# A change to a kernel

A Trainium2 kernel in raw Bass. Each change is traced through the code before it is run; then its result is given, and at the end why.

## The inputs

From the reference program:

~~~python
D_MODEL = 1024
BATCH = 1
SEQ = 256
DEPTH = 1
N_MIXERS = 2
D_RNN = 1280
LRU_BLOCKS = 16
LRU_BLOCK_W = D_RNN // LRU_BLOCKS
CONV_W = 4
LRU_C = 8.0
N_HEADS = 16
N_KV_HEADS = 4
HEAD_DIM = 64
GROUP = N_HEADS // N_KV_HEADS
WINDOW = 128
ATT_BLOCK = WINDOW
Q_DIM = N_HEADS * HEAD_DIM
KV_DIM = N_KV_HEADS * HEAD_DIM
QKV_DIM = Q_DIM + 2 * KV_DIM
N_GROUPS = 4
EXPERTS_PER_GROUP = 8
N_EXPERTS = N_GROUPS * EXPERTS_PER_GROUP
TOP_K = 2
D_EXPERT = 512
MOE_BLOCK = 128
ALPHA = (2 * DEPTH) ** 0.25
BETA = (8 * DEPTH) ** -0.25
LN_EPS = 1e-5
N_REC_LAYERS = (DEPTH + N_MIXERS - 1) // N_MIXERS
N_ATT_LAYERS = DEPTH // N_MIXERS
DEPTH_2 = 2
ALPHA_2 = (2 * DEPTH_2) ** 0.25
BETA_2 = (8 * DEPTH_2) ** -0.25
N_A = (DEPTH_2 + 1) // 2
N_B = DEPTH_2 // 2
D_FF = 2816
ML_HEADS = 4
ML_DQK = D_MODEL // (2 * ML_HEADS)
ML_DV = D_MODEL // ML_HEADS
ML_QK = ML_HEADS * ML_DQK
ML_PROJ = 2 * ML_QK + 2 * D_MODEL + 4 * ML_HEADS
CHUNK = 64
N_Q_HEADS = D_MODEL // HEAD_DIM
BLOCK = 128
def setup_inputs(seed=0):
    out = dict(first_inputs(seed))
    for name, value in second_inputs(seed + 1).items():
        if name != "x":
            out[name + "_2"] = value
    return out
def setup_inputs(seed=0):
    import zlib
    import numpy as np
    out = dict(_drawn_inputs(seed))
    spreads = {}
    factors = {'rec_conv_b': 2.821,
     'rec_b_r': 34.006,
     'rec_b_i': 26.102,
     'moe_b_group': 4.853,
     'moe_b_expert': 4.93,
     'ml_norm_g_2': 26.488,
     'at_sink_2': 31.648}
    for name, (base, spread) in spreads.items():
        noise = np.random.default_rng([zlib.crc32(name.encode()), seed]).standard_normal(out[name].shape)
        drawn = base * np.exp(spread * noise) if base else spread * noise
        out[name] = __import__('jax').numpy.asarray(drawn.astype(out[name].dtype))
    for name, factor in factors.items():
        out[name] = (out[name] * factor).astype(out[name].dtype)
    return out
~~~

## The kernel

This version passes the check below. Parts that the changes do not touch are left out, as marked.

~~~python
from contextlib import ExitStack
import numpy as np
import concourse.bass as bass
from concourse import mybir
F32 = mybir.dt.float32
F32R = mybir.dt.float32r
I32 = mybir.dt.int32
U32 = mybir.dt.uint32
ALU = mybir.AluOpType
ACT = mybir.ActivationFunctionType
AX_X = mybir.AxisListType.X
P = 128
T = 256
TT = T // P
D = 1024
KT = D // P
HALF = 512
D_RNN, NB, BW, CONV = 1280, 16, 80, 4
CH = D_RNN // P
GROUPS = CH // 2
PERIOD = int(np.lcm(BW, P)) // P
def gate_tiles():
    tiles, col = [], 0
    for c in range(PERIOD):
        lo, hi, row = c * P, c * P + P, [(c, 0, P)]
# ... lines 26 to 35 left out
GATE_TILES, GATE_COLS = gate_tiles()
ALPHA = 2.0 ** 0.25
EPS = 1e-5
NG, EPG, NE, FE = 4, 8, 32, 512
C = 64
SLOTS = 2 * T
BLOCKS = T // C
BROWS = NE * 2 * C
ALPHA_2 = 4.0 ** 0.25
FF, FSTEP = 2816, 256
NSTEP = FF // FSTEP
MLH, DQK, DV = 4, 128, 256
NH, HD, NKV = 16, 64, 4
WINDOW = 128
NEG = -1e30
UNIT = 2048
RING = 12
N_LN = 8
SPLIT_NORMS = (1, 3, 4, 6)
class Own:
    def __init__(self, eng, sem):
        self.eng, self.sem, self.n = eng, sem, 0
    def did(self, ins):
        ins.then_inc(self.sem, 1)
        self.n += 1
        return self.n
    def then(self, ins):
        self.eng.wait_ge(self.sem, self.did(ins))
def build(nc, A, out, dbg=None, stages=99):
    ctx = ExitStack()
    with ctx:
        def sb(name, shape, dt=F32):
            return ctx.enter_context(nc.sbuf_tensor(name, shape, dt))
        def sem(name):
            return ctx.enter_context(nc.semaphore(name))
        ring = sb("ring", [P, RING, UNIT])
        arena_at = nc.sbuf_base
        arena = sb("arena", [P, 6 * UNIT])
        split = [[nc.alloc_sbuf_tensor_at(f"split_{kind}_{part}", [P, UNIT], F32R,
                                          offset=arena_at + (2 * j + i) * UNIT * 4)
                  for i, part in enumerate(("hi", "lo"))] for j, kind in enumerate("gud")]
# ... lines 77 to 100 left out
        stats = sb("stats", [P, 2, 2, 6])
# ... lines 102 to 107 left out
        bank = [ctx.enter_context(nc.psum_tensor(f"bank{i}", [P, HALF], F32)) for i in range(8)]
        landed = [sem(f"landed{i}") for i in range(RING)]
        s_x, s_misc, s_gbrow, s_out = sem("s_x"), sem("s_misc"), sem("s_gbrow"), sem("s_out")
        consts, own_dve, own_pool = sem("consts"), sem("own_dve"), sem("own_pool")
        arena_v = lambda a, n: arena[:, a:a + n]
        unit = lambda n: ring[:, n % RING, :]
# ... lines 114 to 118 left out
        UR = 3 * GROUPS
        UA = 2 * RING
        UM = 6 * NE
        def unit_view(n, k):
            return unit(n).rearrange("p (k n) -> p k n", k=k)
        recA_used = sem("recA_used")
        if True:
# ... lines 126 to 130 left out
            G = g_ln
# ... lines 132 to 154 left out
            RT = work
# ... lines 156 to 159 left out
            def rt(a, *shape):
                n = int(np.prod(shape))
                v = RT[:, a:a + n]
                if len(shape) == 2:
                    return v.rearrange("p (a b) -> p a b", b=shape[1])
                if len(shape) == 3:
                    return v.rearrange("p (a b c) -> p a b c", b=shape[1], c=shape[2])
                return v
# ... lines 168 to 189 left out
            NXT = [None]
            rel = {}
            def sync_program(sp):
# ... lines 193 to 209 left out
                if stages >= 2:
# ... lines 211 to 225 left out
                    def first_free(slot):
                        if slot >= UR - RING:
                            sp.wait_ge(recA_used, slot + 1)
                            sp.sem_inc(landed[slot], 16)
                        elif slot < UR - RING - 1:
                            sp.wait_ge(recA_used, RING + slot + 1)
                        else:
                            sp.wait_ge(G["ln_in"], TT)
                    for p in range(2):
                        expert_loads(p, p, lambda j, p=p: first_free(6 * p + j))
                    with sp.Fori(1, NE // 2) as it:
                        for p in range(2):
                            def free(j, p=p):
                                if j < 4:
                                    sp.wait_ge(mo["ha"] if j < 2 else mo["hb"], 2 * it + p - 1)
                                else:
                                    sp.wait_ge(mo["y"], 2 * it + p - 1)
# ... lines 243 to 268 left out
            FIRST = UA + UM
# ... lines 270 to 284 left out
            def add_columns(name, w, c, used, n):
                for j in range(2):
                    at_unit[name, n + j] = FIRST + len(units)
                    units.append((4, w[:, 4 * j:4 * j + 4, c * 512:(c + 1) * 512], used))
                return n + 2
            def add_rows(name, w, m, n, L):
                for j in range(4):
                    at_unit[name, n + j] = FIRST + len(units)
                    units.append((2, w[:, 2 * j:2 * j + 2, :], (mx_used, 3 * m + j + 1) if j < 3 else (G["ln_in"], 2 * L + 2)))
# ... lines 294 to 305 left out
            def unit_used(n):
                if n < FIRST:
                    e, j = (n - UA) // 6, (n - UA) % 6
                    return (mo["ha"] if j < 2 else mo["hb"] if j < 4 else mo["y"]), e + 1
                return units[n - FIRST][2]
            def later_loads(sp):
                last = {3: at_unit["f", 0] + 33, 4: at_unit["f", 1], 5: at_unit["f", 2], 6: at_unit["f", 2] + 33,
                        7: at_unit["f", 3], 99: FIRST + len(units)}.get(stages, FIRST)
                for n in range(FIRST, last):
                    k, src, _ = units[n - FIRST]
                    sp.wait_ge(*unit_used(n - RING))
                    sp.dma_start(unit_view(n, k), src).then_inc(landed[n % RING], 16)
            def here(eng, n):
                eng.wait_ge(landed[n % RING], 16 * (n // RING + 1))
            DONE = [G["ln_tok"], 2 * min(stages, N_LN)]
            ov = {n: sem("ov_" + n) for n in ("load", "xe", "h", "silu", "hm", "tr", "hT", "y", "ysb", "sel", "comb")}
            def each_overflow(eng):
                with eng.Fori(1, BLOCKS) as b:
                    with eng.Fori(0, NE) as e:
                        yield (b - 1) * NE + e, b, e
            def overflow_loads(sp):
                sp.wait_ge(mo["y"], NE)
                for n, b, e in each_overflow(sp):
                    sp.wait_ge(ov["y"], n + 1)
                    for j in range(6):
                        w = (w1, w3)[j % 2] if j < 4 else w2
                        k0, kn = (4 * (j // 2), 4) if j < 4 else (2 * (j - 4), 2)
                        src = w[bass.ds(e, 1), :, k0:k0 + kn, :].rearrange("e p k f -> (e p) k f")
                        sp.dma_start(unit_view(j, kn), src).then_inc(ov["load"], 16)
            def pool_program(pool):
# ... lines 336 to 367 left out
                pool.dma_start(route_w[:, :, NG:], A["moe_w_expert"][0].rearrange("(k p) n -> p k n", p=P)).then_inc(s_route, 16)
                pool.dma_start(route_b[:, 0:NG], A["moe_b_group"][0:1, :].partition_broadcast(P) if False else A["moe_b_group"].broadcast_to((P, NG))).then_inc(s_route, 16)
                pool.dma_start(route_b[:, NG:], A["moe_b_expert"].broadcast_to((P, NE))).then_inc(s_route, 16)
                pool.dma_start(gate_w[:], A["ml_w_in_2"][0].rearrange("(k p) n -> p k n", p=P)[:, :, 3072:3088]).then_inc(ml["param"], 16)
# ... lines 372 to 408 left out
            def norm_dve(dve, own, L, alpha):
# ... lines 410 to 424 left out
                nc.vector.tensor_scalar(x_tok[:, 1, 0:HALF], x_tok[:, 1, 0:HALF], mean_var[:, 1, 0:1], rstd[:, 1:2],
                                        ALU.subtract, ALU.mult).then_inc(G["ln_hat_dve"], 1)
                if L < N_LN - 1:
                    norm_evac_dve(dve, L)
            def norm_evac_dve(dve, L):
# ... lines 430 to 436 left out
                if L in SPLIT_NORMS:
                    n = SPLIT_NORMS.index(L)
                    for b in range(4):
                        dve.wait_ge(G["ln_hi"], 4 * n + b + 1)
                        nc.vector.tensor_tensor(x_lo[:, 2 * b:2 * b + 2, :], xT[:, 2 * b:2 * b + 2, :],
                                                x_hi[:, 2 * b:2 * b + 2, :].bitcast(F32), ALU.subtract).then_inc(G["ln_lo"], 1)
            def norm_act(act, L):
                for t in range(TT):
                    act.wait_ge(G["ln_shift"], 2 * L + t + 1)
                    v = x_tok[:, t, t * HALF:]
                    nc.scalar.activation(v, v, ACT.Identity, scale=rstd[:, t:t + 1], bias=shift[:, t:t + 1]) \
                        .then_inc(G["ln_hat_act"], 1)
            def norm_evac_act(act, L):
# ... lines 450 to 457 left out
                if L in SPLIT_NORMS:
                    for b in range(4):
                        s = G["ln_evac_dve"] if b % 2 else G["ln_evac_act"]
                        act.wait_ge(s, 2 * L + b // 2 + 1)
                        nc.scalar.activation(x_hi[:, 2 * b:2 * b + 2, :], xT[:, 2 * b:2 * b + 2, :], ACT.Copy).then_inc(G["ln_hi"], 1)
            def norm_pe(pe, L):
                for t in range(TT):
                    for k in range(KT):
                        if k == 0 and t == 1:
                            pe.wait_ge(G["ln_hat_dve"], L + 1)
                        elif k == t * KT // 2:
                            pe.wait_ge(G["ln_hat_act"], 2 * L + t + 1)
                        i = nc.tensor.transpose(bank[4 + k // 2][:, (k % 2) * T + t * P:(k % 2) * T + t * P + P],
                                                x_tok[:, t, k * P:(k + 1) * P], ident[:])
                        if t == TT - 1 and k % 2:
                            i.then_inc(G["ln_tr"], 1)
            def xT_ready(pe, L):
                pe.wait_ge(G["ln_evac_act"], 2 * (L + 1))
                pe.wait_ge(G["ln_evac_dve"], 2 * (L + 1))
# ... lines 477 to 479 left out
            GCH = ((0, 512), (512, 768))
# ... lines 481 to 489 left out
            GATE_PIECES = 2 * len(pieces)
            def columns(n, o):
                for b in range(2):
                    for k in range(KT):
                        i = nc.tensor.matmul(o[:, b * T:(b + 1) * T], unit_view(n, KT)[:, k, b * P:(b + 1) * P],
                                             xT[:, k, :], start=(k == 0), stop=(k == KT - 1))
                i.then_inc(recA_used, 1)
# ... lines 497 to 563 left out
            def rec_act(act):
                for b in (0, 2):
                    act.wait_ge(s_xT0, b + 1)
                    nc.scalar.activation(xT[:, 2 * b:2 * b + 2, :], bank[b][:].rearrange("p (a t) -> p a t", a=2), ACT.Copy).then_inc(s_xT0b, 1)
                for g in range(GROUPS):
                    act.wait_ge(recA_used, g + 1)
# ... lines 570 to 573 left out
                for g in range(GROUPS + 2):
                    if g < GROUPS:
# ... lines 576 to 580 left out
                        nc.scalar.activation(xp[g % 2][:, :, CONV - 1:], bank[(GROUPS + g) % 2][:].rearrange("p (b t) -> p b t", b=2),
                                             ACT.Copy).then_inc(r["x_sb"], 1)
                    if g >= 2:
                        q = g - 2
# ... lines 585 to 669 left out
            def moe_pe(pe):
# ... lines 671 to 699 left out
                def hidden(e, p, count):
                    pe.wait_ge(mo["xe"], e + 1)
                    for k in range(KT):
                        for j in range(2):
                            n = 6 * p + 2 * (k // 4) + j
                            if k % 4 == 0:
                                pe.wait_ge(landed[n], count)
                            i = nc.tensor.matmul(bank[4 + p][64 * j:64 * j + 64, :], xe[p][:, k, :], unit_view(n, 4)[:, k % 4, :],
                                                 start=(k == 0), stop=(k == KT - 1))
                        if k % 4 == 3:
                            i.then_inc(mo["ha"] if k < 4 else mo["hb"], 1)
                def down(e, p, count):
                    pe.wait_ge(mo["hT"], e + 1)
                    for k in range(4):
                        n = 6 * p + 4 + k // 2
                        if k % 2 == 0:
                            pe.wait_ge(landed[n], count)
                        for j in range(2):
                            i = nc.tensor.matmul(bank[6][64 * j:64 * j + 64, :], hT_e[p][:, k, :],
                                                 unit_view(n, 2)[:, k % 2, j * HALF:(j + 1) * HALF], start=(k == 0), stop=(k == 3))
                    i.then_inc(mo["y"], 1)
                def turn(e, p):
                    pe.wait_ge(mo["h"], e + 1)
                    for k in range(4):
                        i = nc.tensor.transpose(bank[7][:, k * P:(k + 1) * P], h_e[:, k * P:(k + 1) * P], ident[:])
                    i.then_inc(mo["tr"], 1)
                def combine(e, p, first=False, last=False):
                    pe.wait_ge(mo["ysb"], e + 1)
                    pe.wait_ge(mo["sel"], e + 1)
                    for t in range(TT):
                        for j in range(2):
                            i = nc.tensor.matmul(bank[2 * t + j][:], pick_e[p][64 * j:64 * j + 64, t * P:(t + 1) * P],
                                                 y_e[p][64 * j:64 * j + 64, :], start=first, stop=last, skip_group_check=True)
                        if last:
                            i.then_inc(G["ln_in"], 1)
                    if not last:
                        i.then_inc(mo["comb"], 1)
# ... lines 737 to 784 left out
            def moe_dve(dve, own):
# ... lines 786 to 798 left out
                def first_max(dst, values, vmax, n):
                    for t in range(TT):
                        own.did(nc.vector.scalar_tensor_tensor(out=dst[:, t, :], in0=values[:, t, :], scalar=vmax[:, t:t + 1],
                                                               in1=i_8m[:, 0:n], op0=ALU.is_ge, op1=ALU.mult))
                    dve.wait_ge(own_dve, own.n)
                    th(nc.vector.tensor_reduce(v_m, dst, AX_X, ALU.min))
                    for t in range(TT):
                        own.did(nc.vector.tensor_scalar(dst[:, t, :], dst[:, t, :], v_m[:, t:t + 1], None, ALU.is_equal))
                    dve.wait_ge(own_dve, own.n)
# ... lines 808 to 818 left out
                first_max(oh[1], e_c, v_v2, EPG)
                nc.vector.tensor_tensor(v_ed, v_v2, v_v1, ALU.subtract).then_inc(mo["e2"], 1)
                for kk in range(2):
                    for t in range(TT):
# ... lines 823 to 878 left out
                def select(e, p, b, s1, s):
                    at_e = place[:, b, e:e + 1] if isinstance(e, int) else place[:, b, bass.ds(e, 1)]
                    nc.vector.scalar_tensor_tensor(out=pick_e[p], in0=rows_b[:, 0, :], scalar=at_e, in1=rows_b[:, 2, :],
                                                   op0=ALU.is_equal, op1=ALU.mult).then_inc(s1, 1)
                    nc.vector.scalar_tensor_tensor(out=sel_tmp, in0=rows_b[:, 1, :], scalar=at_e, in1=rows_b[:, 3, :],
                                                   op0=ALU.is_equal, op1=ALU.mult).then_inc(s1, 1)
                def select_sum(p, s):
                    nc.vector.tensor_tensor(pick_e[p], pick_e[p], sel_tmp, ALU.add).then_inc(s, 1)
                def expert(e, p, first=False):
                    if not first:
                        dve.wait_ge(mo["comb"], e - 1)
                    select(e, p, 0, own_sel, None)
                    dve.wait_ge(own_sel, 2 * e + 2)
                    select_sum(p, mo["sel"])
                    dve.wait_ge(mo["silu"], e + 1)
                    nc.vector.tensor_tensor(h_e[64:128, :], sil_e[64:128, :], bank[4 + p][64:128, :], ALU.mult).then_inc(mo["h"], 1)
                    dve.wait_ge(mo["tr"], e + 1)
                    nc.vector.tensor_copy(hT_e[p], bank[7][:].rearrange("p (k c) -> p k c", k=4)[:, :, C:]).then_inc(mo["hT"], 1)
# ... lines 897 to 919 left out
            def moe_act(act):
# ... lines 921 to 928 left out
                def gate(e, p):
                    act.wait_ge(mo["hb"], e + 1)
                    nc.scalar.activation(sil_e[64:128, :], bank[4 + p][0:64, :], ACT.Silu).then_inc(mo["silu"], 1)
                def keep(e, p, first=False):
                    act.wait_ge(mo["y"], e + 1)
                    if not first:
                        act.wait_ge(mo["comb"], e - 1)
                    nc.scalar.activation(y_e[p], bank[6][:], ACT.Copy).then_inc(mo["ysb"], 1)
                gate(0, 0)
                gate(1, 1)
# ... lines 939 to 949 left out
                with act.If(over > C):
                    act.wait_ge(mo["comb"], NE - 1)
                    for n, b, e in each_overflow(act):
# ... lines 953 to 955 left out
                        act.wait_ge(ov["comb"], n + 1)
                        nc.scalar.activation(y_e[0], bank[6][:], ACT.Copy).then_inc(ov["ysb"], 1)
            def moe_pool(pool, own):
                pool.wait_ge(mo["start"], 1)
                pool.wait_ge(mo["gath_ev"], KT)
                def pick(e, p):
                    at = pool.value_load(start_i[0:1, bass.ds(e, 1)] if not isinstance(e, int) else start_i[0:1, e:e + 1],
                                         min_val=0, max_val=SLOTS)
                    nc.gpsimd.tensor_copy(xe[p], xs[:, :, bass.ds(at, C)]).then_inc(mo["xe"], 1)
# ... lines 965 to 971 left out
                with pool.If(over > C):
                    pool.wait_ge(mo["hb"], NE)
                    for n, b, e in each_overflow(pool):
                        pool.wait_ge(ov["h"], n + 1)
                        at = pool.value_load(start_i[0:1, bass.ds(e, 1)], min_val=0, max_val=SLOTS)
                        nc.gpsimd.tensor_copy(xe[0], xs[:, :, bass.ds(at + C * b, C)]).then_inc(ov["xe"], 1)
            pairs = ((0, 0), (0, 1), (1, 0))
            xp_ = (x_hi, x_lo)
            hp_ = (h_hi, h_lo)
            def split_act(act, f, kind, s_):
                n = at_unit["f", f, kind, s_]
                here(act, n)
                if NSTEP * f + s_ > 0:
                    act.wait_ge(f_mm[kind], NSTEP * f + s_)
                nc.scalar.activation(split[kind][0][:], unit(n), ACT.Copy).then_inc(f_hi[kind], 1)
            def split_dve(dve, f, kind, s_):
                n = at_unit["f", f, kind, s_]
                dve.wait_ge(f_hi[kind], NSTEP * f + s_ + 1)
                nc.vector.tensor_tensor(split[kind][1][:], unit(n), split[kind][0][:].bitcast(F32), ALU.subtract) \
                    .then_inc(f_lo[kind], 1)
            def ffn_first_act(act, f):
                split_act(act, f, 0, 0)
                split_act(act, f, 1, 0)
            def ffn_first_dve(dve, f):
                split_dve(dve, f, 0, 0)
                split_dve(dve, f, 1, 0)
            def ffn_act(act, f):
                for s_ in range(NSTEP):
                    c = NSTEP * f + s_
                    act.wait_ge(f_mm[0], c + 1)
                    if c:
                        act.wait_ge(f_h, c)
                    nc.scalar.activation(silu, bank[4 + 2 * (s_ % 2)][:].rearrange("p (a t) -> p a t", a=2),
                                         ACT.Silu).then_inc(f_silu, 1)
                    if s_ < NSTEP - 1:
                        split_act(act, f, 0, s_ + 1)
                    act.wait_ge(f_h, c + 1)
                    nc.scalar.activation(h_hi[:, s_ % 2], h_raw, ACT.Copy).then_inc(f_hhi, 1)
                    if s_ < NSTEP - 1:
                        split_act(act, f, 1, s_ + 1)
                    split_act(act, f, 2, s_)
            def ffn_dve(dve, f):
                for s_ in range(NSTEP):
                    c = NSTEP * f + s_
                    if s_ < NSTEP - 1:
                        split_dve(dve, f, 0, s_ + 1)
                    dve.wait_ge(f_silu, c + 1)
                    dve.wait_ge(f_mm[1], c + 1)
                    if c:
                        dve.wait_ge(f_hhi, c)
                        dve.wait_ge(f_hlo, c)
                    nc.vector.scalar_tensor_tensor(out=h_raw, in0=silu, scalar=0.5,
                                                   in1=bank[5 + 2 * (s_ % 2)][:].rearrange("p (a t) -> p a t", a=2),
                                                   op0=ALU.mult, op1=ALU.mult).then_inc(f_h, 1)
                    dve.wait_ge(f_hhi, c + 1)
                    nc.vector.tensor_tensor(h_lo[:, s_ % 2], h_raw, h_hi[:, s_ % 2].bitcast(F32), ALU.subtract).then_inc(f_hlo, 1)
                    if s_ < NSTEP - 1:
                        split_dve(dve, f, 1, s_ + 1)
                    split_dve(dve, f, 2, s_)
            def ffn_pe(pe, f, L):
                n_split = SPLIT_NORMS.index(L)
                def up(kind, s_, c):
                    pe.wait_ge(f_lo[kind], c + 1)
                    for m in range(2):
                        for k in range(KT):
                            if s_ == 0 and kind == 0 and m == 0 and k % 2 == 0:
                                pe.wait_ge(G["ln_lo"], 4 * n_split + k // 2 + 1)
                            for j, (a, b) in enumerate(pairs):
                                w = split[kind][a][:, k * FSTEP + m * P:k * FSTEP + (m + 1) * P]
                                i = nc.tensor.matmul(bank[4 + 2 * (s_ % 2) + kind][:, m * T:(m + 1) * T], w, xp_[b][:, k, :],
                                                     start=(k == 0 and j == 0), stop=(k == KT - 1 and j == 2))
                    i.then_inc(f_mm[kind], 1)
                def down(s_, c, first=False, last=False):
                    pe.wait_ge(f_hlo, c + 1)
                    pe.wait_ge(f_lo[2], c + 1)
                    for t in range(TT):
                        for k in range(2):
                            for j, (a, b) in enumerate(pairs):
                                for hf in range(2):
                                    w = split[2][b][:, k * D + hf * HALF:k * D + (hf + 1) * HALF]
                                    i = nc.tensor.matmul(bank[2 * t + hf][:], hp_[a][:, s_ % 2, k, t * P:(t + 1) * P], w,
                                                         start=(first and k == 0 and j == 0), stop=(last and k == 1 and j == 2))
                        if last:
                            i.then_inc(G["ln_in"], 1)
                    if not last:
                        i.then_inc(f_mm[2], 1)
                base = NSTEP * f
                for s_ in range(3):
                    up(0, s_, base + s_)
                    up(1, s_, base + s_)
                    if s_:
                        down(s_ - 1, base + s_ - 1, first=(s_ == 1))
                with pe.Fori(0, (NSTEP - 3) // 2) as it:
                    for q in range(2):
                        c = base + 3 + 2 * it + q
                        up(0, 3 + q, c)
                        up(1, 3 + q, c)
                        down(2 + q, c - 1)
                down(NSTEP - 1, base + NSTEP - 1, last=True)
                pe.sem_inc(f_mm[2], 1)
            gate_w = sb("ml_gate_w", [P, KT, 16])
            gate_b = sb("ml_gate_b", [P, 16])
            sink = sb("at_sink", [P, NH])
            MS = sb("ml_small", [P, 192])
            mask = x_parts[:, 0:768].rearrange("p (d c) -> p d c", d=2)
            q_T = arena[:, 0:1024].rearrange("p (h t) -> p h t", h=MLH)
            k_T = arena[:, 1024:2048].rearrange("p (h t) -> p h t", h=MLH)
            v_tok = arena[:, 2048:4096].rearrange("p (t d) -> p t d", t=TT)
            o_t = arena[:, 4096:6144].rearrange("p (t d) -> p t d", t=TT)
            Wb = [arena[:, 6144 + i * 1024:7168 + i * 1024].rearrange("p (t d s) -> p t d s", t=TT, d=2) for i in range(2)]
            diag = arena[:, 6144:8192].rearrange("p (t c j) -> p t c j", t=TT, c=8)
            p_tot = [arena[:, 8192 + i * 512:8704 + i * 512].rearrange("p (t s) -> p t s", t=TT) for i in range(2)]
            p_T = [arena[:, 9216 + i * 512:9728 + i * 512].rearrange("p (s j) -> p s j", s=TT) for i in range(2)]
            y_T = arena[:, 10240:12288].rearrange("p (k t) -> p k t", k=KT)
            h_tok = xT[:].rearrange("p k t -> p (k t)").rearrange("p (t d) -> p t d", t=TT)
            B_bank = (6, 7, 0, 1)
            def ms(a, *shape):
                n = int(np.prod(shape))
                v = MS[:, a:a + n]
                return v.rearrange("p (a b) -> p a b", b=shape[1]) if len(shape) == 2 else \
                    v.rearrange("p (a b c) -> p a b c", b=shape[1], c=shape[2]) if len(shape) == 3 else v
# ... lines 1093 to 1103 left out
            AS = sb("at_small", [P, 192])
# ... lines 1105 to 1110 left out
            ML_U = lambda n: at_unit["ml", n]
            def ml_pe(pe):
# ... lines 1113 to 1119 left out
                def heads(u0, banks, s):
                    for j in range(2):
                        here(pe, ML_U(u0 + j))
                    for h in range(MLH):
                        for k in range(KT):
                            w = unit_view(ML_U(u0 + k // 4), 4)[:, k % 4, h * P:(h + 1) * P]
                            i = nc.tensor.matmul(bank[banks[h // 2]][:, (h % 2) * T:(h % 2) * T + T], w, xT[:, k, :],
                                                 start=(k == 0), stop=(k == KT - 1))
                        if h % 2:
                            i.then_inc(s, 1)
                def rows(u0, banks, s, free):
                    for hf in range(2):
                        for j in range(2):
                            here(pe, ML_U(u0 + 2 * hf + j))
                        for t in range(TT):
                            if free and free[2 * hf + t]:
                                pe.wait_ge(*free[2 * hf + t])
                            for k in range(KT):
                                w = unit_view(ML_U(u0 + 2 * hf + k // 4), 4)[:, k % 4, :]
                                i = nc.tensor.matmul(bank[banks[2 * hf + t]][:], xT[:, k, t * P:(t + 1) * P], w,
                                                     start=(k == 0), stop=(k == KT - 1))
                            i.then_inc(s, 1)
                heads(0, (1, 2), ml["q"])
                pe.wait_ge(ml["logf"], 1)
                for d in range(2):
                    for t in range(TT):
                        o = bank[0][:, 64 + t * 8 + d * 4:68 + t * 8 + d * 4]
                        m = upper if d == 0 else lower
                        other = t != d
                        i = nc.tensor.matmul(o, m[:], logf[:, t, d, :], start=True, stop=not other)
# ... lines 1150 to 1156 left out
                pe.wait_ge(ml["vs"], 4)
                for h in range(MLH):
                    for d in range(2):
                        for t in range(TT):
# ... lines 1161 to 1164 left out
                def scores(h):
                    for t in range(TT):
                        i = nc.tensor.matmul(bank[2 + h % 2][:, t * T:(t + 1) * T], q_T[:, h, t * P:(t + 1) * P], k_T[:, h, :],
                                             start=True, stop=True)
                    i.then_inc(ml["s"], 1)
                scores(0)
                for h in range(MLH):
                    if h + 1 < MLH:
                        scores(h + 1)
                    pe.wait_ge(ml["p"], h + 1)
                    for s_ in range(TT):
                        for t in range(TT):
                            i = nc.tensor.transpose(bank[4][:, s_ * T + t * P:s_ * T + t * P + P],
                                                    p_tot[h % 2][:, t, s_ * P:(s_ + 1) * P], ident[:])
                    i.then_inc(ml["tr"], 1)
                    pe.wait_ge(ml["pt"], h + 1)
                    if h:
                        pe.wait_ge(ml["h3"], h)
                    for t in range(TT):
                        for s_ in range(TT):
                            i = nc.tensor.matmul(bank[5][:, t * T:(t + 1) * T], p_T[h % 2][:, s_, t * P:(t + 1) * P],
                                                 v_tok[:, s_, h * DV:(h + 1) * DV], start=(s_ == 0), stop=(s_ == 1))
                    i.then_inc(ml["h"], 1)
                pe.wait_ge(ml["y"], MLH)
                branch_out(pe, h_tok, "ml", 12, 0)
            def branch_out(pe, rows, name, u0, m):
                for k in range(KT):
                    for t in range(TT):
                        i = nc.tensor.transpose(bank[4 + k // 2][:, (k % 2) * T + t * P:(k % 2) * T + t * P + P],
                                                rows[:, t, k * P:(k + 1) * P], ident[:])
                    if k % 2:
                        i.then_inc(mx_tr, 1)
                yT_ = y_T if name == "ml" else y_Ta
                for u in range(4):
                    here(pe, at_unit[name, u0 + u])
                    pe.wait_ge(mx_dve if u % 2 else mx_act, 2 * m + u // 2 + 1)
                    w = unit_view(at_unit[name, u0 + u], 2)
                    for k in range(2):
                        for t in range(TT):
                            for hf in range(2):
                                i = nc.tensor.matmul(bank[2 * t + hf][:], yT_[:, 2 * u + k, t * P:(t + 1) * P],
                                                     w[:, k, hf * HALF:(hf + 1) * HALF], start=(u == 0 and k == 0),
                                                     stop=(u == 3 and k == 1))
                            if u == 3 and k == 1:
                                i.then_inc(G["ln_in"], 1)
                    if u < 3:
                        i.then_inc(mx_used, 1)
            def ml_act(act):
# ... lines 1213 to 1216 left out
                for j in range(2):
                    act.wait_ge(ml["q"], j + 1)
                    nc.scalar.activation(q_T[:, 2 * j:2 * j + 2, :], bank[1 + j][:].rearrange("p (a t) -> p a t", a=2),
                                         ACT.Copy).then_inc(ml["qs"], 1)
                for j in range(4):
                    hf, t = j // 2, j % 2
                    act.wait_ge(ml["o"], j + 1)
                    nc.scalar.activation(o_t[:, t, hf * HALF:(hf + 1) * HALF], bank[2 + j][:], ACT.Tanh, scale=0.5).then_inc(ml["os"], 1)
                def exps(h):
                    act.wait_ge(ml["nm"], h + 1)
                    for t in range(TT):
                        for d in range(2):
                            nc.scalar.activation(Wb[h % 2][:, t, d, :], Wb[h % 2][:, t, d, :], ACT.Exp,
                                                 bias=n_m[h % 2][:, t, d:d + 1])
                    nc.scalar.activation(floor[h % 2], floor[h % 2], ACT.Exp).then_inc(ml["exp"], 1)
                exps(0)
                for h in range(MLH):
                    if h + 1 < MLH:
                        exps(h + 1)
                    act.wait_ge(ml["tr"], h + 1)
                    nc.scalar.activation(p_T[h % 2], bank[4][:].rearrange("p (s j) -> p s j", s=TT), ACT.Copy).then_inc(ml["pt"], 1)
                for b in (0, 2):
                    act.wait_ge(mx_tr, b + 1)
                    for k in (2 * b, 2 * b + 1):
                        i = nc.scalar.activation(y_T[:, k, :], bank[4 + b][:, (k % 2) * T:(k % 2) * T + T], ACT.Copy,
                                                 scale=ng_half[:, k:k + 1])
                    i.then_inc(mx_act, 1)
            def ml_dve(dve, own):
                th = own.then
                own.did(nc.vector.tensor_scalar(ng_half, ngT[:], 0.5, None, ALU.mult))
                dve.wait_ge(ml["gp"], 1)
# ... lines 1248 to 1255 left out
                for t in range(TT):
                    i = nc.vector.scalar_tensor_tensor(out=logf[:, t], in0=gp[:, t, :, 1, :], scalar=0.0, in1=lg1[:, t],
                                                       op0=ALU.min, op1=ALU.subtract)
                i.then_inc(ml["logf"], 1)
                dve.wait_ge(ml["cum"], 1)
                th(nc.vector.tensor_copy(gcum, bank[0][:, 64:80].rearrange("p (t d h) -> p t d h", t=TT, d=2)))
                for t in range(TT):
                    own.did(nc.vector.tensor_tensor(b_t[:, t], gp[:, t, :, 0, :], gcum[:, t], ALU.subtract))
                dve.wait_ge(own_dve, own.n)
                for t in range(TT):
# ... lines 1266 to 1271 left out
                for j in range(4):
                    hf, t = j // 2, j % 2
                    dve.wait_ge(ml["v"], j + 1)
                    nc.vector.tensor_copy(v_tok[:, t, hf * HALF:(hf + 1) * HALF], bank[(5, 6, 7, 1)[j]][:]).then_inc(ml["vs"], 1)
                def weights(h):
                    q = h % 2
                    if h == 0:
                        dve.wait_ge(ml["mask"], 2)
                        dve.wait_ge(ml["b"], MLH)
                    for t in range(TT):
                        off = P * (1 - t)
                        own.did(nc.vector.tensor_tensor(Wb[q][:, t], bank[B_bank[h]][:].rearrange("p (d s) -> p d s", d=2),
                                                        mask[:, :, off:off + T], ALU.add))
                    dve.wait_ge(own_dve, own.n)
                    th(nc.vector.tensor_reduce(mx[q], Wb[q], AX_X, ALU.max))
                    own.did(nc.vector.tensor_scalar(n_m[q], mx[q], 0.0, -1.0, ALU.max, ALU.mult))
                    dve.wait_ge(own_dve, own.n)
                    nc.vector.tensor_tensor(floor[q], n_m[q], gcum[:, :, :, h], ALU.subtract).then_inc(ml["nm"], 1)
                def probs(h):
                    q = h % 2
                    dve.wait_ge(ml["exp"], h + 1)
                    dve.wait_ge(ml["s"], h + 1)
                    for t in range(TT):
                        for d in range(2):
                            w = Wb[q][:, t, d, :]
                            own.did(nc.vector.scalar_tensor_tensor(out=w, in0=bank[2 + q][:, t * T:(t + 1) * T], scalar=DQK ** -0.5,
                                                                   in1=w, op0=ALU.mult, op1=ALU.mult,
                                                                   accum_out=den[q][:, t, d:d + 1]))
                    dve.wait_ge(own_dve, own.n)
                    own.did(nc.vector.tensor_tensor(floor[q], floor[q], den[q], ALU.max))
                    dve.wait_ge(own_dve, own.n)
                    th(nc.vector.scalar_tensor_tensor(out=den[q], in0=den[q], scalar=-1.0, in1=floor[q], op0=ALU.mult, op1=ALU.max))
                    th(nc.vector.reciprocal(den[q], den[q]))
                    for t in range(TT):
                        own.did(nc.vector.tensor_scalar(p_tot[q][:, t, :], Wb[q][:, t, 0, :], den[q][:, t, 0:1], None, ALU.mult))
                    dve.wait_ge(own_dve, own.n)
                    for t in range(TT):
                        i = nc.vector.scalar_tensor_tensor(out=p_tot[q][:, t, :], in0=Wb[q][:, t, 1, :], scalar=den[q][:, t, 1:2],
                                                           in1=p_tot[q][:, t, :], op0=ALU.mult, op1=ALU.add)
                    i.then_inc(ml["p"], 1)
                def head_norm(h):
                    dve.wait_ge(ml["h"], h + 1)
                    for t in range(TT):
                        own.did(nc.vector.bn_stats(stats[:, t, 0, :], bank[5][:, t * T:(t + 1) * T]))
                    dve.wait_ge(own_dve, own.n)
                    for t in range(TT):
                        own.did(nc.vector.bn_aggr(mv4[:, t, :], stats[:, t, 0, :]))
                    dve.wait_ge(own_dve, own.n)
                    nc.vector.tensor_scalar(ve4, mv4[:, :, 1], EPS, None, ALU.add).then_inc(ml["ve"], 1)
                    dve.wait_ge(ml["rs"], h + 1)
                    for t in range(TT):
                        i = nc.vector.tensor_scalar(h_tok[:, t, h * DV:(h + 1) * DV], bank[5][:, t * T:(t + 1) * T], mv4[:, t, 0:1],
                                                    rs4[:, t:t + 1], ALU.subtract, ALU.mult)
                    i.then_inc(ml["h3"], 1)
                    dve.wait_ge(ml["h3"], h + 1)
                    for t in range(TT):
                        v = h_tok[:, t, h * DV:(h + 1) * DV]
                        i = nc.vector.scalar_tensor_tensor(out=v, in0=o_t[:, t, h * DV:(h + 1) * DV], scalar=1.0, in1=v,
                                                           op0=ALU.add, op1=ALU.mult)
                    i.then_inc(ml["y"], 1)
                weights(0)
                for h in range(MLH):
                    probs(h)
                    if h + 1 < MLH:
                        weights(h + 1)
                    head_norm(h)
                for b in (1, 3):
                    dve.wait_ge(mx_tr, b + 1)
                    for k in (2 * b, 2 * b + 1):
                        i = nc.vector.tensor_scalar(y_T[:, k, :], bank[4 + b][:, (k % 2) * T:(k % 2) * T + T], ng_half[:, k:k + 1],
                                                    None, ALU.mult)
                    i.then_inc(mx_dve, 1)
            def ml_pool(pool, own):
                own.did(nc.gpsimd.memset(mask, 0.0))
                pool.wait_ge(own_pool, own.n)
                nc.gpsimd.affine_select(out=mask[:, 0, :], in_=mask[:, 0, :], compare_op=ALU.is_ge, fill=NEG, base=P,
                                        pattern=[[-1, 3 * P]], channel_multiplier=1).then_inc(ml["mask"], 1)
                nc.gpsimd.affine_select(out=mask[:, 1, :], in_=mask[:, 1, :], compare_op=ALU.is_ge, fill=NEG, base=-P,
                                        pattern=[[1, 3 * P]], channel_multiplier=-1).then_inc(ml["mask"], 1)
                for h in range(MLH):
                    pool.wait_ge(ml["ve"], h + 1)
                    nc.gpsimd.tensor_tensor(rs4, ve4, neg_half[:, 0:TT], ALU.pow).then_inc(ml["rs"], 1)
# ... lines 1354 to 1356 left out
            NSB = 3
# ... lines 1358 to 1363 left out
            AT_U = lambda n: at_unit["at", n]
            def at_pe(pe):
# ... lines 1366 to 1391 left out
                def scores(h):
                    if h == 0:
                        pe.wait_ge(at["ka"], 1)
                        pe.wait_ge(at["kd"], 1)
                    c, r0, g = h // 2, (h % 2) * HD, h // 4
                    pe.wait_ge(at["qa"] if c // 2 % 2 == 0 else at["qd"], c // 4 + 1)
                    for t in range(TT):
                        i = nc.tensor.matmul(bank[h % 2][:, t * T:(t + 1) * T], qa_T[r0:r0 + HD, c, t * P:(t + 1) * P],
                                             ka_T[r0:r0 + HD, g, :], start=True, stop=True)
                    i.then_inc(at["s"], 1)
# ... lines 1402 to 1414 left out
                def mix(h):
                    g = h // 4
                    pe.wait_ge(at["pt"], h + 1)
                    if h % 4 == 0 and g >= 2:
                        pe.wait_ge(at["oe"], g - 1)
                    ob = bank[4 + g % 2][:].rearrange("p (t h d) -> p t h d", t=TT, h=4)
                    for t in range(TT):
                        for s_ in range(TT):
                            i = nc.tensor.matmul(ob[:, t, h % 4, :], pa_T[h % 2][:, s_, t * P:(t + 1) * P],
                                                 va_t[:, s_, g * HD:(g + 1) * HD], start=(s_ == 0), stop=(s_ == 1))
                    i.then_inc(at["o"], 1)
# ... lines 1426 to 1435 left out
            def at_act(act):
                act.wait_ge(at["k"], 1)
                nc.scalar.activation(ka_T[:, 0:2, :], bank[0][:].rearrange("p (a t) -> p a t", a=2), ACT.Copy).then_inc(at["ka"], 1)
                for j in (0, 2):
                    act.wait_ge(at["q"], j + 1)
                    nc.scalar.activation(qa_T[:, 2 * j:2 * j + 2, :], bank[3 + j][:].rearrange("p (a t) -> p a t", a=2), ACT.Copy) \
                        .then_inc(at["qa"], 1)
                def evac(h):
                    act.wait_ge(at["tr"], h + 1)
                    if h >= 2:
                        act.wait_ge(at["o"], h - 1)
                    nc.scalar.activation(pa_T[h % 2], bank[2 + h % 2][:].rearrange("p (s j) -> p s j", s=TT), ACT.Copy).then_inc(at["pt"], 1)
                for h in range(NH):
                    act.wait_ge(at["nm"], h + 1)
# ... lines 1450 to 1479 left out
                def finish(g):
                    dve.wait_ge(at["sum"], g + 1)
                    h4 = slice(4 * g, 4 * g + 4)
                    th(nc.vector.tensor_tensor(a_rec[:, :, h4], a_sum[:, :, h4], a_ds[:, :, h4], ALU.add))
                    th(nc.vector.reciprocal(a_rec[:, :, h4], a_rec[:, :, h4]))
                    dve.wait_ge(at["o"], 4 * g + 4)
                    for t in range(TT):
                        i = nc.vector.tensor_tensor(o_tok[:, t, g * 256:(g + 1) * 256].rearrange("p (h d) -> p h d", h=4),
                                                    bank[4 + g % 2][:, t * T:(t + 1) * T].rearrange("p (h d) -> p h d", h=4),
                                                    a_rec[:, t, h4].unsqueeze(2).broadcast_to((P, 4, HD)), ALU.mult)
                    i.then_inc(at["oe"], 1)
# ... lines 1491 to 1516 left out
            def at_pool(pool, own):
                nc.gpsimd.iota(dist, pattern=[[-1, 3 * P]], base=P, channel_multiplier=1,
                               allow_small_or_imprecise_dtypes=True).then_inc(at["iota"], 1)
            S = stages
# ... lines 1521 to 1610 left out
            def _(sp):
                sync_program(sp)
            @block.gpsimd
            def _(pool):
                pool_program(pool)
_INS = ['x', 'rec_w_in', 'rec_conv_w', 'rec_conv_b', 'rec_w_r', 'rec_b_r', 'rec_w_i', 'rec_b_i', 'rec_lambda',
# ... lines 1617 to 1619 left out
def kernel(**inputs):
# ... lines 1621 to 1626 left out
    for name in _INS:
        a = _np.ascontiguousarray(inputs[name])
        arrays[f"in_{name}_dram"] = a
        args[name] = nc.dram_tensor(f"in_{name}_dram", a.shape, _mybir.dt.from_np(a.dtype), kind="ExternalInput").ap()
    out = nc.dram_tensor("out_0_dram", (1, T, D), F32, kind="ExternalOutput").ap()
# ... lines 1632 to 1635 left out
~~~

## The check

Each version is built for the chip and then run in the instruction-level simulator with its race detector on. The run must end, and the outputs must be finite and agree with the reference within bounds. A version can fail by a data race, a semaphore race, a deadlock, NaN or inf, wrong values, a read of memory that it has not written, or a refusal by the build. The simulator fills memory that was never written with NaN and refuses most reads of bytes that still belong to an earlier tile.

## Change 1, to the kernel above

~~~diff
--- before.py
+++ after.py
@@ -978,24 +978,30 @@
             pairs = ((0, 0), (0, 1), (1, 0))
             xp_ = (x_hi, x_lo)
             hp_ = (h_hi, h_lo)
+            def place_of(kind, s_):
+                return split[1] if kind == 2 and s_ == NSTEP - 1 else split[kind]
             def split_act(act, f, kind, s_):
                 n = at_unit["f", f, kind, s_]
                 here(act, n)
-                if NSTEP * f + s_ > 0:
+                if kind == 2 and s_ == NSTEP - 1:
+                    act.wait_ge(f_mm[1], NSTEP * (f + 1))
+                elif NSTEP * f + s_ > 0:
                     act.wait_ge(f_mm[kind], NSTEP * f + s_)
-                nc.scalar.activation(split[kind][0][:], unit(n), ACT.Copy).then_inc(f_hi[kind], 1)
+                if kind == 1 and s_ == 0 and f > 0:
+                    act.wait_ge(f_mm[2], NSTEP * f)
+                nc.scalar.activation(place_of(kind, s_)[0][:], unit(n), ACT.Copy).then_inc(f_hi[kind], 1)
             def split_dve(dve, f, kind, s_):
                 n = at_unit["f", f, kind, s_]
                 dve.wait_ge(f_hi[kind], NSTEP * f + s_ + 1)
-                nc.vector.tensor_tensor(split[kind][1][:], unit(n), split[kind][0][:].bitcast(F32), ALU.subtract) \
+                hi, lo = place_of(kind, s_)
+                nc.vector.tensor_tensor(lo[:], unit(n), hi[:].bitcast(F32), ALU.subtract) \
                     .then_inc(f_lo[kind], 1)
             def ffn_first_act(act, f):
                 split_act(act, f, 0, 0)
-                split_act(act, f, 1, 0)
             def ffn_first_dve(dve, f):
                 split_dve(dve, f, 0, 0)
-                split_dve(dve, f, 1, 0)
             def ffn_act(act, f):
+                split_act(act, f, 1, 0)
                 for s_ in range(NSTEP):
                     c = NSTEP * f + s_
                     act.wait_ge(f_mm[0], c + 1)
@@ -1011,6 +1017,7 @@
                         split_act(act, f, 1, s_ + 1)
                     split_act(act, f, 2, s_)
             def ffn_dve(dve, f):
+                split_dve(dve, f, 1, 0)
                 for s_ in range(NSTEP):
                     c = NSTEP * f + s_
                     if s_ < NSTEP - 1:
@@ -1042,13 +1049,14 @@
                                                      start=(k == 0 and j == 0), stop=(k == KT - 1 and j == 2))
                     i.then_inc(f_mm[kind], 1)
                 def down(s_, c, first=False, last=False):
+                    weights = split[1] if last else split[2]
                     pe.wait_ge(f_hlo, c + 1)
                     pe.wait_ge(f_lo[2], c + 1)
                     for t in range(TT):
                         for k in range(2):
                             for j, (a, b) in enumerate(pairs):
                                 for hf in range(2):
-                                    w = split[2][b][:, k * D + hf * HALF:k * D + (hf + 1) * HALF]
+                                    w = weights[b][:, k * D + hf * HALF:k * D + (hf + 1) * HALF]
                                     i = nc.tensor.matmul(bank[2 * t + hf][:], hp_[a][:, s_ % 2, k, t * P:(t + 1) * P], w,
                                                          start=(first and k == 0 and j == 0), stop=(last and k == 1 and j == 2))
                         if last:
@@ -1178,11 +1186,11 @@
                                                     p_tot[h % 2][:, t, s_ * P:(s_ + 1) * P], ident[:])
                     i.then_inc(ml["tr"], 1)
                     pe.wait_ge(ml["pt"], h + 1)
-                    if h:
-                        pe.wait_ge(ml["h3"], h)
+                    if h >= 2:
+                        pe.wait_ge(ml["h3"], h - 1)
                     for t in range(TT):
                         for s_ in range(TT):
-                            i = nc.tensor.matmul(bank[5][:, t * T:(t + 1) * T], p_T[h % 2][:, s_, t * P:(t + 1) * P],
+                            i = nc.tensor.matmul(bank[(5, 6)[h % 2]][:, t * T:(t + 1) * T], p_T[h % 2][:, s_, t * P:(t + 1) * P],
                                                  v_tok[:, s_, h * DV:(h + 1) * DV], start=(s_ == 0), stop=(s_ == 1))
                     i.then_inc(ml["h"], 1)
                 pe.wait_ge(ml["y"], MLH)
@@ -1230,11 +1238,12 @@
                                                  bias=n_m[h % 2][:, t, d:d + 1])
                     nc.scalar.activation(floor[h % 2], floor[h % 2], ACT.Exp).then_inc(ml["exp"], 1)
                 exps(0)
+                exps(1)
                 for h in range(MLH):
-                    if h + 1 < MLH:
-                        exps(h + 1)
                     act.wait_ge(ml["tr"], h + 1)
                     nc.scalar.activation(p_T[h % 2], bank[4][:].rearrange("p (s j) -> p s j", s=TT), ACT.Copy).then_inc(ml["pt"], 1)
+                    if h + 2 < MLH:
+                        exps(h + 2)
                 for b in (0, 2):
                     act.wait_ge(mx_tr, b + 1)
                     for k in (2 * b, 2 * b + 1):
@@ -1278,6 +1287,8 @@
                     if h == 0:
                         dve.wait_ge(ml["mask"], 2)
                         dve.wait_ge(ml["b"], MLH)
+                    if h >= 2:
+                        dve.wait_ge(ml["p"], h - 1)
                     for t in range(TT):
                         off = P * (1 - t)
                         own.did(nc.vector.tensor_tensor(Wb[q][:, t], bank[B_bank[h]][:].rearrange("p (d s) -> p d s", d=2),
@@ -1312,7 +1323,7 @@
                 def head_norm(h):
                     dve.wait_ge(ml["h"], h + 1)
                     for t in range(TT):
-                        own.did(nc.vector.bn_stats(stats[:, t, 0, :], bank[5][:, t * T:(t + 1) * T]))
+                        own.did(nc.vector.bn_stats(stats[:, t, 0, :], bank[(5, 6)[h % 2]][:, t * T:(t + 1) * T]))
                     dve.wait_ge(own_dve, own.n)
                     for t in range(TT):
                         own.did(nc.vector.bn_aggr(mv4[:, t, :], stats[:, t, 0, :]))
@@ -1320,7 +1331,7 @@
                     nc.vector.tensor_scalar(ve4, mv4[:, :, 1], EPS, None, ALU.add).then_inc(ml["ve"], 1)
                     dve.wait_ge(ml["rs"], h + 1)
                     for t in range(TT):
-                        i = nc.vector.tensor_scalar(h_tok[:, t, h * DV:(h + 1) * DV], bank[5][:, t * T:(t + 1) * T], mv4[:, t, 0:1],
+                        i = nc.vector.tensor_scalar(h_tok[:, t, h * DV:(h + 1) * DV], bank[(5, 6)[h % 2]][:, t * T:(t + 1) * T], mv4[:, t, 0:1],
                                                     rs4[:, t:t + 1], ALU.subtract, ALU.mult)
                     i.then_inc(ml["h3"], 1)
                     dve.wait_ge(ml["h3"], h + 1)
@@ -1330,11 +1341,14 @@
                                                            op0=ALU.add, op1=ALU.mult)
                     i.then_inc(ml["y"], 1)
                 weights(0)
+                weights(1)
                 for h in range(MLH):
                     probs(h)
-                    if h + 1 < MLH:
-                        weights(h + 1)
-                    head_norm(h)
+                    if h + 2 < MLH:
+                        weights(h + 2)
+                    if h:
+                        head_norm(h - 1)
+                head_norm(MLH - 1)
                 for b in (1, 3):
                     dve.wait_ge(mx_tr, b + 1)
                     for k in (2 * b, 2 * b + 1):
~~~

### Trace

1. The diff in order.
 - `place_of` maps kind 2 at `s_ == NSTEP - 1` (10) to `split[1]`, arena columns 4096:8192, instead of `split[2]`, 8192:12288.
 - `split_act`: that piece waits on `f_mm[1]`; kind 1, step 0, f > 0 gains a wait on `f_mm[2]`.
 - `split_dve`: both operands come from `place_of`.
 - `ffn_first_act`/`ffn_first_dve` lose piece (1,0); `ffn_act`/`ffn_dve` begin with it.
 - `down`: the last one reads `split[1]`.
 - `ml_pe`: the head product alternates banks 5 and 6; the `h3` wait becomes `h - 1` from h = 2.
 - `ml_act`: `exps(1)` moves ahead; `exps(h + 2)` follows each `p_T` copy.
 - `ml_dve`: `weights` gains a wait on `p`; `head_norm` reads alternating banks; weights run two heads ahead and `head_norm` one behind.

2. Counts of `f_mm`. With NSTEP 11, `up(1, ...)` runs for three unrolled steps plus 4 trips of 2, so `f_mm[1]` rises by 11 per f. Non-last downs: c = 0 and 1, then c-1 = 2..9 in the loop, which is 10; `pe.sem_inc(f_mm[2], 1)` makes 11. Thus `f_mm[1] >= 11(f+1)` means every `up(1)` of this f has completed, and `f_mm[2] >= 11f` is reachable.

3. Can the last down piece overwrite `split[1]` while `up(1,10)` reads it? ACT at s_=10 waits `f_mm[1] >= 11(f+1)` before writing hi. That increment rides on the last matmul of `up(1,10)`, and the Trainium skill states that matmuls complete in program order. DVE writes lo only after `f_hi[2] >= 11f+11`, behind the same wait. DVE's earlier read of `split[1]` hi for (1,10) precedes `f_lo[1]`, which `up(1,10)` awaited. `down(10, last=True)` waits `f_lo[2] >= 11f+11`. The buffer has the same shape and F32R dtype. Ordered.

4. Can piece (1,0) of the next f overwrite `split[1]` while the last down reads it? The added wait is `f_mm[2] >= 11f`, but the eleventh increment is a bare `pe.sem_inc`, which can fire before the matmuls end. That wait alone is insufficient, so another order is needed. `ffn_act` waits `f_mm[0] >= c+1`; `up(0,0)` waits `G["ln_lo"]`, which DVE gives after `G["ln_hi"]`, which ACT gives in `norm_evac_act`. So `norm_evac_act` of the feeding norm must stand before the loop in ACT's queue, or the passing base would hang. Piece (1,0) now opens `ffn_act`, so it stands behind that norm, provided `ffn_act` is called whole, after it. The norm's evacuation waits on evacuated transposes, on normalised `x_tok`, and through `ln_in` on `i.then_inc(G["ln_in"], 1)`, attached to the last down's final matmuls. The x_hi copies visibly wait on `ln_evac_*`. The call sites and part of the norm are left out, but this chain is forced by the printed waits. The remaining f (1 to 2 back to back) has the same norm between.

5. Is there a hang from the moved piece? ACT: (0,0) early, norm, (1,0), then wait `f_mm[0]`. DVE: `split_dve(1,0)` needs `f_hi[1] >= 11f+1`, given by ACT at once. PE: `up(0,0)` needs `f_lo[0]`, `up(1,0)` needs `f_lo[1]`. The consumption order of ring units (0,0),(1,0),(0,1) stays as it was, so in-order loads behind `unit_used(n - RING)` still progress. At s_=10 ACT waits `f_mm[1]`, already implied by `f_h >= c+1`. No cycle.

6. Does a later stage write columns 4096:8192 while the last down still reads them? In ml these are `o_t` and `Wb`/`diag`. `o_t` is written by ACT after `ml["o"]`, from products of the new xT, hence after the norm. The `diag` writer is on left-out lines, as are the attention views; no printed line shows an early write. `mask` lies in `x_parts`, not the arena.

7. ml DVE order by hand: W0, W1, P0, W2, P1, W3, N0, P2, N1, P3, N2, N3. `nm` reaches 1, 2 before P0, 3 after W2, 4 after W3. ACT: E0 (nm 1), E1 (nm 2), copy 0 (tr 1), E2 (nm 3), copy 1 (tr 2), E3 (nm 4), copies 2 and 3. P0 needs exp 1 and s 1, giving p 1; PE transposes, tr 1, pt 1, head product 0. P1 needs exp 2, available, and s 2, issued before PE waited p 1. N0 needs h 1. P2 needs exp 3, from E2, behind only copy 0. PE head 2 waits h3 ≥ 1 (N0); head 3 waits h3 ≥ 2 (N1, before P3). N3 needs head 3, which needs p 4 from P3. Everything ends, with y at 4.

8. Is W1 early over live `diag`? `diag` covers 6144:8192, both Wb halves. W0 waits `ml["b"] >= MLH`, the count for all four heads, and W1 follows it. The bank 7 value evacuation is a DVE copy earlier than the B matmuls, which wait `vs` 4. Closed by the `b` wait.

9. Reuse of pair buffers. W2 overwrites `Wb[0]` while P0's final pair reads it: the new wait p ≥ 1 covers it, with W3 needing p ≥ 2. `floor[0]` and `n_m[0]`: E0 finished before P0 passed exp 1. `den[0]` in P2: its last reader is covered by the same p wait. `p_tot[0]` in P2: removed order matters, since formerly N1 stood ahead. Now N0 does, waiting h ≥ 1; product 0 follows transposes 0 on PE, so `p_tot[0]` is free. P3 stands behind N1, h ≥ 2, for `p_tot[1]`. `p_T[0]` copy 2 waits tr 3, issued after product 0.

10. Banks. `B_bank[0]` is 6, read by W0; product 1 writes bank 6 after pt 2, behind p 2, behind W0. Product 2 into bank 5 waits h3 ≥ 1, N0's last bank read; product 3 into bank 6 waits h3 ≥ 2. With N0 reading bank 5, PE may write bank 6, a different bank. Scores use 2 and 3: scores(2) follows p 1, scores(3) follows p 2. W2 and W3 read banks 0 and 1, untouched until `branch_out`, which waits y ≥ 4. Its transposes into 4..7 therefore follow N3. `start` over each half of bank 6 clears only bits of a finished group.

11. `ve4`, `rs4`, `mv4` and `stats` stay single, but each `head_norm` ends by waiting `rs` and `h3` before the next begins. Values read are the same as before, only scheduled differently; head h uses bank `(5, 6)[h % 2]` in both PE and DVE.

12. No fault is found. The riskiest access is piece (1,0) over `split[1]` still read by the last down. The `sem_inc` does not close it; the `ln_in` increment on the matmul and ACT's position behind the norm do. The remaining doubt is unseen call sites and arena writers. The forecast is a pass.

Verdict before the run: it passes the check (chance of passing: 87 in 100).

### Result

The version passed the check.

## Why change 1 passed

A near version failed with a data race:

~~~text
RaceCondition: Single-core race (core 0)
WRITE(arena) without proper synchronization with prior op READ(arena) which is DVE instruction #518, but this WRITE is only synchronized with DVE instructions through #517.
Prior Instruction I-6052 : DVE TensorScalarPtr wait:S[own_dve]>=200 out=[dt.float32@arena_set+8192:[[12288, 128], [1, 256]]] in=[dt.float32@arena_set+6400:[[12288, 128], [1, 256]], dt.float32@ml_small_set+137:[[192, 128], [1, 1]], dt.float32@arena_set+8192:[[12288, 128], [1, 256]]] op0=AluOpType.mult reverse0=False op1=AluOpType.add reverse1=False apply_transpose=False is_tensor_scalar_addr=False is_scalar_tensor_tensor=True is_tensor_tensor_scan=False negate_second_output=False 
[cut]
~~~

From that version to this one:

~~~diff
--- before.py
+++ after.py
@@ -1288,4 +1288,6 @@
                         dve.wait_ge(ml["mask"], 2)
                         dve.wait_ge(ml["b"], MLH)
+                    if h >= 2:
+                        dve.wait_ge(ml["p"], h - 1)
                     for t in range(TT):
                         off = P * (1 - t)
~~~

The exposed place is the reuse of `Wb[q]` on DVE. The reordered loop now runs `probs(0)` and then `weights(2)`. `probs(0)` ends with an unwaited pair: for each `t`, `scalar_tensor_tensor` reads `Wb[q][:, t, 1, :]`, and only the last carries `i.then_inc(ml["p"], 1)`. `weights(2)` then writes `Wb[0]` by `tensor_tensor`.

Earlier, `head_norm(0)` stood between them, and its `dve.wait_ge(ml["h"], h + 1)` implied `p` 1: PE transposes head 0 only after `pe.wait_ge(ml["p"], h + 1)`. The reordering moves that wait behind `weights(2)`. The added `dve.wait_ge(ml["p"], h - 1)` restores it: 1 for `weights(2)`, 2 for `weights(3)`.

The near version lacks just these two lines. The message names I-6052: output at arena 8192, which is `p_tot[0]` at t = 0, and input at 6400, which is 6144 + 256, `Wb[0]` with t = 0, d = 1, mult then add. That is the first of the final pair. The unnamed write is likely the first `tensor_tensor` of `weights(2)`, synchronised only through #517.

The rule comes from the message: queue position on DVE does not order a write behind an earlier read; a wait or an explicit drain must. The chip's behaviour here was not run, and the Trainium skill's measured same-engine hazard is read-after-write, not this write-after-read.

The trace in hindsight. The forecast was right. Step 9 decided it: "the new wait p ≥ 1 covers it, with W3 needing p ≥ 2" names the very read and write that the near version left unordered. Step 7 gave the DVE order behind it. Step 4 rested on unseen call sites and partly left-out norm lines, so its words "forced by the printed waits" are too strong: no printed line of the norm waits on `ln_in`. Step 6 rested on unseen arena writers. The pass settles those doubts only as far as the checker found no race there; the step 4 chain itself was not isolated by any run.

To carry over. When a software pipeline is reordered on one engine, list the waits inside each block moved out from between a buffer's last read and its next write, and check that a remaining wait still covers that read's completion.
